# A change to a kernel

A Trainium2 kernel in Tile for eight cores. Each change is traced through the code before it is run; then its result is given, and at the end why.

## The inputs

From the reference program:

~~~python
D_MODEL = 1024
BATCH = 1
SEQ = 1024
DEPTH = 1
N_META = 16
HEAD_DIM = 64
N_Q_HEADS = 16
N_KV_HEADS = 4
GQA_GROUP = N_Q_HEADS // N_KV_HEADS
WINDOW = 128
SSM_WIDTH = D_MODEL
SSM_GROUP_CH = 16
SSM_GROUPS = SSM_WIDTH // SSM_GROUP_CH
SSM_STATE = 64
D_FF = -(-8 * D_MODEL // (3 * 256)) * 256
Q_W = N_Q_HEADS * HEAD_DIM
KV_W = N_KV_HEADS * HEAD_DIM
IN_COLS = Q_W + 2 * KV_W + SSM_WIDTH + 2 * D_MODEL
EPS = 1e-6
DT_MIN = 1e-3
DT_MAX = 1e-1
kernel_name = "hybrid_swa_sink_s5_gated_block"
_drawn_inputs = setup_float32
def setup_float32(seed: int = 0) -> dict:
    key = jax.random.key(0)
    ks = jax.random.split(key, 24)
    f32 = jnp.float32
    nrm = lambda k, shape, s: jax.random.normal(k, shape, f32) * s
    gain = lambda k, shape: 1.0 + 0.02 * jax.random.normal(k, shape, f32)
    n_idx = jnp.arange(SSM_STATE, dtype=f32)
    return {
        "x": nrm(ks[0], (BATCH, SEQ, D_MODEL), 1.0),
        "meta_tokens": nrm(ks[1], (N_META, D_MODEL), 1.0),
        "norm_mix": gain(ks[2], (DEPTH, D_MODEL)),
        "w_in": nrm(ks[3], (DEPTH, D_MODEL, IN_COLS), D_MODEL ** -0.5),
        "q_norm": gain(ks[4], (DEPTH, HEAD_DIM)),
        "k_norm": gain(ks[5], (DEPTH, HEAD_DIM)),
        "attn_sinks": nrm(ks[6], (DEPTH, N_Q_HEADS), 0.5),
        "lam_re": -0.5 + nrm(ks[7], (DEPTH, SSM_GROUPS, SSM_STATE), 0.01),
        "lam_im": math.pi * n_idx + nrm(ks[8], (DEPTH, SSM_GROUPS, SSM_STATE), 0.01),
        "log_dt": jax.random.uniform(ks[9], (DEPTH, SSM_GROUPS), f32, math.log(DT_MIN), math.log(DT_MAX)),
        "ssm_b_re": nrm(ks[10], (DEPTH, SSM_GROUPS, SSM_STATE, SSM_GROUP_CH), (2 * SSM_GROUP_CH) ** -0.5),
        "ssm_b_im": nrm(ks[11], (DEPTH, SSM_GROUPS, SSM_STATE, SSM_GROUP_CH), (2 * SSM_GROUP_CH) ** -0.5),
        "ssm_c_re": nrm(ks[12], (DEPTH, SSM_GROUPS, SSM_GROUP_CH, SSM_STATE), (2 * SSM_STATE) ** -0.5),
        "ssm_c_im": nrm(ks[13], (DEPTH, SSM_GROUPS, SSM_GROUP_CH, SSM_STATE), (2 * SSM_STATE) ** -0.5),
        "ssm_d": nrm(ks[14], (DEPTH, SSM_WIDTH), 1.0),
        "w_glu": nrm(ks[15], (DEPTH, SSM_WIDTH, 2 * D_MODEL), SSM_WIDTH ** -0.5),
        "attn_branch_norm": gain(ks[16], (DEPTH, D_MODEL)),
        "ssm_branch_norm": gain(ks[17], (DEPTH, D_MODEL)),
        "w_out": nrm(ks[18], (DEPTH, D_MODEL, D_MODEL), D_MODEL ** -0.5),
        "norm_ffn": gain(ks[19], (DEPTH, D_MODEL)),
        "w_ffn_in": nrm(ks[20], (DEPTH, D_MODEL, 2 * D_FF), D_MODEL ** -0.5),
        "w_ffn_out": nrm(ks[21], (DEPTH, D_FF, D_MODEL), D_FF ** -0.5),
    }
def setup_float32(seed=0):
    import zlib
    import numpy as np
    out = dict(_drawn_inputs(seed))
    spreads = {}
    factors = {'norm_mix': 2.837,
     'q_norm': 6.578,
     'k_norm': 5.64,
     'attn_sinks': 8.0,
     'lam_re': 8.0,
     'ssm_b_re': 2.708,
     'ssm_b_im': 2.736,
     'ssm_c_re': 2.701,
     'ssm_c_im': 2.689,
     'attn_branch_norm': 6.016,
     'ssm_branch_norm': 5.989,
     'norm_ffn': 4.592}
    for name, (base, spread) in spreads.items():
        noise = np.random.default_rng([zlib.crc32(name.encode()), seed]).standard_normal(out[name].shape)
        drawn = base * np.exp(spread * noise) if base else spread * noise
        out[name] = __import__('jax').numpy.asarray(drawn.astype(out[name].dtype))
    for name, factor in factors.items():
        out[name] = (out[name] * factor).astype(out[name].dtype)
    return out
def setup_inputs():
    return {k: jnp.asarray(v).astype(jnp.bfloat16) for k, v in setup_float32(0).items()}
~~~

## The kernel

This version passes the check below. Parts that the changes do not touch are left out, as marked.

~~~python
import math
import ml_dtypes
import numpy as np
from concourse import bass, mybir
from concourse import replica_groups as rg
BF = mybir.dt.bfloat16
F32 = mybir.dt.float32
I32 = mybir.dt.int32
ACTF = mybir.ActivationFunctionType
ALU = mybir.AluOpType
AX = mybir.AxisListType
ALL8 = ("core_a", "core_b", "hbm")
G8 = [list(range(8))]
EPS = 1e-6
NEG = -1e30
NB = 144
TWO_PI = 2.0 * math.pi
def input_shard_spec():
    g = (None, ALL8, None)
    g4 = (None, ALL8, None, None)
    return {
        "lam_re": g,
        "lam_im": g,
        "log_dt": (None, ALL8),
        "ssm_b_re": g4,
        "ssm_b_im": g4,
        "ssm_c_re": g4,
        "ssm_c_im": g4,
        "ssm_d": (None, ALL8),
        "w_ffn_out": (None, "hbm", None),
    }
def _consts():
    c = np.zeros((128, 808), np.float32)
    q = np.arange(128)[:, None]
# ... lines 35 to 47 left out
    return c.astype(ml_dtypes.bfloat16)
def _route(arm, rank):
    nid = arm.node_id_4 & 1
    src = rg.logical_to_physical_core_id(arm.logical, nid)
    dst = rg.logical_to_physical_core_id(arm.logical - arm.logical % 8 + rank, nid)
    pa = rg.CoreAddress.from_physical(dst)
    return dict(pid=pa.pnc, routing_id=pa.rid, dma_engine_mask=rg.get_dma_mask_from_physical(src, dst))
def mate(arm):
    return _route(arm, (arm.logical % 8) ^ 1)
def root(arm):
    nid = arm.node_id_4 & 1
    first = arm.logical - arm.logical % 8
    phys = [rg.logical_to_physical_core_id(first + r, nid) for r in range(8)]
    total = sum(bin(rg.get_dma_mask_from_physical(p, phys[0])).count("1") for p in phys)
    return _route(arm, 0), total
def kernel(tc, ins, outs):
    nc = tc.nc
    V, S, T, P, SY = nc.vector, nc.scalar, nc.tensor, nc.gpsimd, nc.sync
# ... lines 66 to 73 left out
    ftab = nc.inline_tensor(fl, name="ftab")
    pid_s = nc.sync.partition_id()
    pid_p = nc.gpsimd.partition_id()
# ... lines 77 to 82 left out
    ):
        def psum(tag, shape, dt=F32):
            return ps.tile(shape, dt, tag=tag, name=tag)
        def wchunk(shape, dt=BF):
            return wr.tile(shape, dt, tag="wr", name="wchunk")
        w_in_k = w_in[0].rearrange("(k p) c -> p k c", p=128)
        gate = []
        def load_cols(src_k, c0, n=512, split=4):
            t = wchunk([128, 8, n])
            m = 8 // split
            for b in range(split):
                ks = slice(b * m, b * m + m)
                d = SY.dma_start(out=t[:, ks, :], in_=src_k[:, ks, c0 : c0 + n])
                if gate:
                    tc.add_manual_dep(
                        d.ins, gate.pop().name,
                        mybir.DependencyInfo(mybir.DependencyClass.Sync, mybir.DependencyReason.DATA),
                        reason="the exchange goes first",
                    )
            return t
        xo = cst.tile([128, 1024], BF, name="xo")
        xp = cst.tile([128, 1024], BF, tag="xp", name="xp")
        xm = cst.tile([16, 1024], BF, name="xm")
        con = cst.tile([128, 808], BF, name="con")
        prm0 = cst.tile([8, 128], BF, name="prm0")
        prm = cst.tile([64, 128], BF, name="prm")
        ldt = cst.tile([64, 2], BF, name="ldt")
        V.memset(prm[:], 0.0)
        SY.dma_start(out=xo[:], in_=x[0, bass.ds(pid_s * 128, 128), :])
        S.dma_start(out=con[:], in_=ctab[:, :])
        S.dma_start(out=prm0[:], in_=ins["norm_mix"][0].rearrange("(a b) -> a b", a=8))
        P.dma_start(out=prm[16:20, :], in_=ins["lam_re"][0].rearrange("(i g) p -> i (g p)", i=4))
        P.dma_start(out=prm[20:24, :], in_=ins["lam_im"][0].rearrange("(i g) p -> i (g p)", i=4))
        S.dma_start(out=ldt[32:36, :], in_=ins["log_dt"][0].rearrange("(i g) -> i g", i=4))
        S.dma_start(out=prm[24:25, :], in_=ins["ssm_d"][:, :])
        for r, nm in ((25, "q_norm"), (26, "k_norm")):
            P.dma_start(
                out=prm[r : r + 1, :].rearrange("a (u d) -> a u d", u=2),
                in_=ins[nm][:, :].unsqueeze(1).broadcast_to((1, 2, 64)),
            )
        P.dma_start(out=prm[27:28, :], in_=ftab[bass.ds(pid_p, 1), :])
        S.dma_start(out=xm[:], in_=ins["meta_tokens"][:, :])
        wu = [load_cols(w_in_k, 1536 + 512 * c) for c in range(2)]
        bq = [cst.tile([128, 4, 16], BF, name=f"bq{r}") for r in range(2)]
        cd = [cst.tile([128, 2, 64], BF, name=f"cd{r}") for r in range(2)]
        for r, sfx in enumerate(("re", "im")):
            (P, S)[r].dma_start(
                out=bq[r][:], in_=ins["ssm_b_" + sfx][0].rearrange("(i g) p c -> (g p) i c", i=4)
            )
            (P, S)[r].dma_start(
# ... lines 133 to 136 left out
        SY.dma_start(out=xp[:], in_=x[0, bass.ds(((pid_s + 7) % 8) * 128, 128), :])
        wum = cst.tile([128, 8, 128], BF, name="wum")
        SY.dma_start(out=wum[:], in_=w_in_k[:, :, bass.ds(pid_s * 128 + 1536, 128)])
        snk = cst.tile([1, 16], BF, name="snk")
        P.dma_start(out=snk[:], in_=ins["attn_sinks"][:, :])
        wq = [load_cols(w_in_k, 512 * c) for c in range(2)]
        ident = con[:, 0:128]
        n9 = con[:, 648:657]
        nb = con[:, 657:801]
        idf = cst.tile([128, 128], F32, name="idf")
        V.tensor_copy(idf[:], ident)
        mhalf = cst.tile([128, 16], F32, name="mhalf")
        V.memset(mhalf[:], -0.5)
        def rsqrt(dst, src, eps):
            shp = list(dst.shape)
            v = wk.tile([128, 16], F32, tag="rs_v", name="rs_v")[: shp[0], : shp[1]]
            P.tensor_scalar(v, src, eps, None, ALU.add)
            P.tensor_tensor(dst, v, mhalf[: shp[0], : shp[1]], ALU.pow)
        junk = cst.tile([128, 272], BF, name="junk")
        junk2 = cst.tile([128, 1024], BF, name="junk2")
        pc0 = psum("tp", [128, 8], BF)
        T.transpose(pc0[:], prm0[:], ident[:8, :8])
        gmixt = cst.tile([128, 8], F32, name="gmixt")
        V.tensor_scalar(gmixt[:], pc0[:], 32.0, None, ALU.mult)
        gmix = gmixt[:]
        def norm_T(xt, parts, name):
            ss = cst.tile([128, 1], F32, name="ss" + name)
            S.activation(junk2[:parts, :], xt[:parts, :], ACTF.Square, accum_out=ss[:parts, :])
            rs = cst.tile([128, 1], F32, name="rs" + name)
            rsqrt(rs[:parts, :], ss[:parts, :], 1024 * EPS)
            dgs = cst.tile([128, 2, 128], BF, name="dgs" + name)
            dh, dl = dgs[:parts, 0, :parts], dgs[:parts, 1, :parts]
            V.tensor_scalar(dh, ident[:parts, :parts], rs[:parts, :], None, ALU.mult)
            V.scalar_tensor_tensor(dl, ident[:parts, :parts], rs[:parts, :], dh, ALU.mult, ALU.subtract)
            dst = cst.tile([128, 8, parts], BF, name="xT" + name)
            for c in range(2):
                pt = psum("mm", [128, 4, 128])
                for k in range(4):
                    kk = c * 4 + k
                    for d, dg_ in ((0, dh), (1, dl)):
                        T.matmul(
                            pt[:, k, :parts], lhsT=xt[:parts, kk * 128 : kk * 128 + 128], rhs=dg_,
                            start=(d == 0), stop=(d == 1),
                        )
                V.tensor_tensor(
                    dst[:, c * 4 : c * 4 + 4, :], pt[:, :, :parts],
                    gmix[:, c * 4 : c * 4 + 4].unsqueeze(2).broadcast_to((128, 4, parts)), ALU.mult,
                )
            return dst
        xoT = norm_T(xo, 128, "o")
        us = cst.tile([128, 8, 8, 16], BF, tag="s5", name="us")
        for c2 in range(2):
            pu = psum("mm", [128, 4, 128])
            for c in range(4):
                for k in range(8):
# ... lines 192 to 198 left out
            for c in range(4):
                (S.copy if c % 2 else V.tensor_copy)(
                    us[:, c2 * 4 + c, :, :], pu[:, c, :].rearrange("p (b i) -> p i b", i=8)
                )
        u9 = cst.tile([128, 9, 8, 16], BF, name="u9")
        uT = u9[:, 1:9]
        with tc.collective(replica_groups=G8, shared_outs=[uT], sems=1) as cc:
            (recv,) = cc.sems
            inc = cc.remote_dma_broadcast_einops(
# ... lines 208 to 216 left out
        for nm in ("attn_branch_norm", "ssm_branch_norm", "norm_ffn"):
            t = cst.tile([128, 1024], BF, name="gv" + nm)
            SY.dma_start(out=t[:], in_=ins[nm][0:1, :].broadcast_to((128, 1024)))
            gvs.append(t)
        V.tensor_copy(
            prm[32:36, :].rearrange("i (g p) -> i g p", g=2),
            ldt[32:36, :].unsqueeze(2).broadcast_to((4, 2, 64)),
        )
        pcp = psum("tp", [128, 64], BF)
        T.transpose(pcp[:], prm[:], ident[:64, :64])
        pc = cst.tile([128, 64], F32, name="pc")
        V.tensor_copy(pc[:], pcp[:])
        gg = cst.tile([128, 1], F32, name="gg")
        V.tensor_scalar(gg[:], pc[:, 25:26], pc[:, 26:27], None, ALU.mult)
        lr, li = pc[:, 16:20], pc[:, 20:24]
        dt_ = cst.tile([128, 4], F32, name="dt_")
        S.activation(dt_[:], pc[:, 32:36], ACTF.Exp)
        lrdt = cst.tile([128, 4], F32, name="lrdt")
        V.tensor_tensor(lrdt[:], lr, dt_[:], ALU.mult)
        fcy = cst.tile([128, 4], F32, name="fcy")
        V.scalar_tensor_tensor(fcy[:], li, 1.0 / TWO_PI, dt_[:], ALU.mult, ALU.mult)
        def trig(f4, nvec, n, nm):
            ph = cst.tile([128, 2, 4, n], F32, tag="s1", name="ph")
            ki = cst.tile([128, 2, 4, n], I32, tag="s2", name="ki")
            V.tensor_tensor(
                ph[:, 0], f4.unsqueeze(2).broadcast_to((128, 4, n)),
                nvec.unsqueeze(1).broadcast_to((128, 4, n)), ALU.mult,
            )
            V.tensor_scalar(ph[:, 1], ph[:, 0], 0.25, None, ALU.add)
            V.tensor_copy(ki[:], ph[:])
            V.tensor_tensor(ph[:], ph[:], ki[:], ALU.subtract)
            sc = cst.tile([128, 2, 4, n], F32, tag="s4" if nm == "B" else "sc9", name="sc" + nm)
            S.activation(sc[:], ph[:], ACTF.Sin, scale=6.283184)
            return ph, sc
        ph9, sc9 = trig(fcy[:], n9, 9, "9")
        f8 = cst.tile([128, 4], F32, name="f8")
        V.tensor_copy(f8[:], ph9[:, 0, :, 8])
        _, scB = trig(f8[:], nb, NB, "B")
        mag = cst.tile([128, 4, 9], F32, name="mag")
        V.tensor_tensor(
            mag[:], lrdt[:].unsqueeze(2).broadcast_to((128, 4, 9)),
            n9.unsqueeze(1).broadcast_to((128, 4, 9)), ALU.mult,
        )
        S.activation(mag[:], mag[:], ACTF.Exp)
        pw = cst.tile([128, 2, 4, 9], F32, name="pw")
        V.tensor_tensor(pw[:], sc9[:], mag[:].unsqueeze(1).broadcast_to((128, 2, 4, 9)), ALU.mult)
        r8 = cst.tile([128, 4, 2, NB], F32, tag="s3", name="r8")
        V.tensor_copy(
            r8[:].rearrange("p i r b -> p i (r b)"), mag[:, :, 8:9].broadcast_to((128, 4, 2 * NB))
        )
        V.memset(r8[:, :, :, 0:1], 0.0)
        t4 = [cst.tile([128, 4], F32, name=f"t4{i}") for i in range(6)]
        nr, den, fr, fi, ta, tb = [t[:] for t in t4]
        ni = pw[:, 0, :, 1]
        V.tensor_scalar(nr, pw[:, 1, :, 1], -1.0, None, ALU.add)
        V.tensor_tensor(ta, lr, lr, ALU.mult)
        V.tensor_tensor(tb, li, li, ALU.mult)
        V.tensor_tensor(den, ta, tb, ALU.add)
        V.reciprocal(den, den)
        V.tensor_tensor(ta, nr, lr, ALU.mult)
        V.tensor_tensor(tb, ni, li, ALU.mult)
        V.tensor_tensor(ta, ta, tb, ALU.add)
        V.tensor_tensor(fr, ta, den, ALU.mult)
        V.tensor_tensor(ta, ni, lr, ALU.mult)
        V.tensor_tensor(tb, nr, li, ALU.mult)
        V.tensor_tensor(ta, ta, tb, ALU.subtract)
        V.tensor_tensor(fi, ta, den, ALU.mult)
        bb = cst.tile([128, 2, 4, 16], F32, name="bb")
        tq = [cst.tile([128, 4, 16], F32, name=f"tq{i}") for i in range(4)]
        frb = fr.unsqueeze(2).broadcast_to((128, 4, 16))
        fib = fi.unsqueeze(2).broadcast_to((128, 4, 16))
        P.tensor_tensor(tq[0][:], bq[0][:], frb, ALU.mult)
        P.tensor_tensor(tq[1][:], bq[1][:], fib, ALU.mult)
        P.tensor_tensor(tq[2][:], bq[1][:], frb, ALU.mult)
        P.tensor_tensor(tq[3][:], bq[0][:], fib, ALU.mult)
        P.tensor_tensor(bb[:, 0], tq[0][:], tq[1][:], ALU.subtract)
        P.tensor_tensor(bb[:, 1], tq[2][:], tq[3][:], ALU.add)
        ct = cst.tile([128, 2, 4, 16], F32, name="ct")
        for r in range(2):
            pt = psum("tp", [128, 4, 2, 16], BF)
            T.transpose(
                pt[:].rearrange("p i g c -> p (i g c)"), cd[r][:].rearrange("p a b -> p (a b)"), ident
            )
            for g in range(2):
                V.tensor_copy(ct[64 * g : 64 * g + 64, r], pt[64 * g : 64 * g + 64, :, g, :])
        def powers_times(mat, nt, nm, neg_im):
            d = cst.tile([128, 2, nt, 4, 2, 16], BF, tag="s1" if nm == "b" else "s2", name="pd" + nm)
            P.memset(d[:], 0.0)
            pr = pw[:, 1, :, 0:nt].rearrange("p i t -> p t i").unsqueeze(3).broadcast_to((128, nt, 4, 16))
            pi = pw[:, 0, :, 0:nt].rearrange("p i t -> p t i").unsqueeze(3).broadcast_to((128, nt, 4, 16))
            mr = mat[:, 0].unsqueeze(1).broadcast_to((128, nt, 4, 16))
            mi = mat[:, 1].unsqueeze(1).broadcast_to((128, nt, 4, 16))
            q = [wk.tile([128, 9, 4, 16], F32, tag="pq", name="pq", bufs=4)[:, :nt] for i in range(4)]
            V.tensor_tensor(q[0], pr, mr, ALU.mult)
            V.tensor_tensor(q[1], pi, mi, ALU.mult)
            P.tensor_tensor(q[2], pi, mr, ALU.mult)
            P.tensor_tensor(q[3], pr, mi, ALU.mult)
            for g in range(2):
                sl = slice(64 * g, 64 * g + 64)
                V.tensor_tensor(d[sl, 0, :, :, g, :], q[0][sl], q[1][sl], ALU.subtract)
                if neg_im:
                    for t in range(nt):
                        pass
                    V.scalar_tensor_tensor(
                        d[sl, 1, :, :, g, :].rearrange("p t i c -> p (t i) c"),
                        q[2][sl].rearrange("p t i c -> p (t i) c"), -1.0,
                        q[3][sl].rearrange("p t i c -> p (t i) c"), ALU.mult, ALU.subtract,
                    )
                else:
                    V.tensor_tensor(d[sl, 1, :, :, g, :], q[2][sl], q[3][sl], ALU.add)
            return d
        bd = powers_times(bb, 8, "b", False)
        cad = powers_times(ct, 9, "c", True)
        lb = cst.tile([128, 2, 8, 128], BF, tag="s5", name="lb")
        for r in range(2):
            pt = psum("tp", [128, 8, 128], BF)
            for t in range(8):
                T.transpose(pt[:, t, :], bd[:, r, t].rearrange("p i g c -> p (i g c)"), ident)
            (S.copy if r else V.tensor_copy)(lb[:, r], pt[:])
        pkt = psum("tp", [128, 8, 32])
        for i in range(4):
            for r in range(2):
                T.matmul(
                    pkt[32 * i : 32 * i + 32, :, :],
                    lhsT=bd[:, r, 0, i].rearrange("p g c -> p (g c)"),
                    rhs=cad[:, r, 0:8, i].rearrange("p t g c -> p t (g c)"),
                    start=(r == 0),
                    stop=(r == 1),
                    tile_position=(0, 32 * i),
                )
        kbd = cst.tile([128, 8, 128], BF, name="kbd")
        P.memset(kbd[:], 0.0)
        for i in range(4):
            V.tensor_copy(kbd[32 * i : 32 * i + 32, :, 32 * i : 32 * i + 32], pkt[32 * i : 32 * i + 32])
        dg = cst.tile([128, 128], BF, name="dg")
        V.tensor_scalar(dg[:], ident, pc[:, 24:25], None, ALU.mult)
        xmT = norm_T(xm, 16, "m")
        xpT = norm_T(xp, 128, "p")
        um = u9[:, 0]
        V.memset(um, 0.0)
        pum = psum("mm", [128, 16])
        for k in range(8):
            T.matmul(pum[:], lhsT=wum[:, k, :], rhs=xmT[:, k, :], start=(k == 0), stop=(k == 7))
        V.tensor_copy(um[:, :, 14:16], pum[:].rearrange("p (b i) -> p i b", i=8))
        kT = cst.tile([128, 2, 4, 272], BF, tag="s6", name="kT")
        vs = []
        for nm, xt, parts, c0 in (("p", xpT, 128, 0), ("o", xoT, 128, 128), ("m", xmT, 16, 256)):
# ... lines 364 to 366 left out
            v = cst.tile([parts, 256], BF, name="v" + nm)
            S.copy(v[:], pk[:, 256:512])
            vs.append(v)
            ksq = wk.tile([128, 256], F32, tag="ksq", name="ksq")[:parts, :]
            S.activation(ksq, pk[:, 0:256], ACTF.Square)
            kss = wk.tile([128, 4], F32, tag="kss", name="kss")[:parts, :]
            V.tensor_reduce(kss, ksq.rearrange("p (h d) -> p h d", h=4), AX.X, ALU.add)
            krs = wk.tile([128, 4], F32, tag="krs", name="krs")[:parts, :]
            rsqrt(krs, kss, 64 * EPS)
            kn = wk.tile([128, 4, 2, 64], F32, tag="pq", bufs=4, name="kn")[:parts]
# ... lines 377 to 390 left out
            V.scalar_tensor_tensor(
                kT[:, 1, :, c0 : c0 + parts], pt[:, :, :parts], gg[:], kh, ALU.mult, ALU.subtract
            )
        vp, vo, vm = vs
        pvm = psum("tp", [64, 256], F32)
        T.matmul(pvm[:], lhsT=con[0:16, 384:448], rhs=vm[:], start=True, stop=True)
        vbd = cst.tile([64, 2, 4, 4, 64], BF, name="vbd")
        P.memset(vbd[:], 0.0)
        pv4 = pvm[:].rearrange("p (v d) -> p v d", v=4)
        for g in range(2):
            V.tensor_tensor(
                vbd[:, g, :, 2 * g : 2 * g + 2, :],
                pv4.unsqueeze(2).broadcast_to((64, 4, 2, 64)),
                con[0:64, 512 + 2 * g : 514 + 2 * g].unsqueeze(1).unsqueeze(3).broadcast_to((64, 4, 2, 64)),
                ALU.mult,
            )
        qT = cst.tile([128, 2, 8, 128], BF, name="qT")
        qsq = cst.tile([128, 8, 128], BF, tag="qz", name="qsq")
# ... lines 409 to 425 left out
        qrs = cst.tile([128, 16], F32, name="qrs")
        qss = cst.tile([128, 16], F32, name="qss")
        V.tensor_copy(qss[:], pss[:])
        rsqrt(qrs[:], qss[:], EPS)
        nqrs = cst.tile([128, 16], F32, name="nqrs")
# ... lines 431 to 433 left out
        sink = cst.tile([128, 16], F32, name="sink")
        V.tensor_copy(sink[:], psk[:])
        nsink = cst.tile([128, 16], F32, name="nsink")
        V.tensor_scalar(nsink[:], psk[:], -1.0, None, ALU.mult)
        mask = cst.tile([128, 272], BF, name="mask")
        V.memset(mask[:, 256:272], 0.0)
        V.tensor_scalar(mask[:, 0:128], con[:, 128:256], pc[:, 27:28], None, ALU.add)
        V.tensor_copy(mask[:, 128:256], con[:, 256:384])
        st = cst.tile([128, 4, 2, NB], BF, name="st")
        for i in range(4):
            rows = slice(32 * i, 32 * i + 32)
            px = psum("sc", [128, 2, NB])
            for r in range(2):
                for j in range(8):
# ... lines 448 to 453 left out
            m1 = wk.tile([128, 2, NB], F32, tag="m1", name="m1")
            m2 = wk.tile([128, 2, NB], F32, tag="m2", name="m2")
            xr = wk.tile([128, 2, NB], F32, tag="xr", name="xr")
# ... lines 457 to 460 left out
            ws = wk.tile([128, 2, NB], F32, tag="ws", name="ws")
# ... lines 462 to 465 left out
            m3 = wk.tile([128, 2, NB], F32, tag="m1", name="m3")
            m4 = wk.tile([128, 2, NB], F32, tag="m2", name="m4")
# ... lines 468 to 471 left out
        zs = cst.tile([128, 8, 128], BF, tag="qz", name="zs")
# ... lines 473 to 502 left out
        zT = cst.tile([128, 8, 128], BF, name="zT")
        with tc.collective(replica_groups=G8, shared_outs=[zT[:]], sems=1) as cc:
            (recv,) = cc.sems
            inc = cc.remote_dma_broadcast_einops(
# ... lines 507 to 509 left out
        sg = cst.tile([128, 4, 512], BF, name="sg")
        def gate_cols(c):
            pg = psum("mm", [128, 512])
            for k in range(8):
                T.matmul(pg[:], lhsT=xoT[:, k, :], rhs=wg[c][:, k, :], start=(k == 0), stop=(k == 7))
            th = wk.tile([128, 512], BF, tag="th", name="th")
            S.activation(th[:], pg[:], ACTF.Tanh, scale=0.5)
            g1 = wk.tile([128, 512], BF, tag="g1", name="g1")
            gvc = gvs[c // 2][:, (c % 2) * 512 : (c % 2) * 512 + 512]
            P.tensor_tensor(g1[:], th[:], gvc, ALU.mult)
            P.tensor_tensor(sg[:, c, :], g1[:], gvc, ALU.add)
        attn = cst.tile([128, 16, 64], BF, tag="xp", name="attn")
        nm_ = cst.tile([128, 16], F32, name="nm_")
        sm_ = cst.tile([128, 16], F32, name="sm_")
        ass = cst.tile([128, 4], F32, name="ass")
        mgss = cst.tile([128, 2, 1024], BF, tag="s3", name="mgss")
        mg, ssm = mgss[:, 0], mgss[:, 1]
        for kv in range(4):
            pall = wk.tile([128, 4, 272], BF, tag="pall", name="pall")
# ... lines 529 to 547 left out
            pT = wk.tile([128, 4, 2, 128], BF, tag="pT", name="pT")
# ... lines 549 to 553 left out
            pm = wk.tile([128, 4, 16], BF, tag="pm", name="pm")
# ... lines 555 to 557 left out
            pmT = wk.tile([64, 128], BF, tag="pmT", name="pmT")
            V.tensor_copy(pmT[:], ptm[:])
            po = psum("acc", [128, 4, 64])
            def meta_values(g):
                T.matmul(
                    po[:].rearrange("p h d -> p (h d)"), lhsT=pmT[:],
                    rhs=vbd[:, g, kv].rearrange("p h d -> p (h d)"),
                    start=(g == 0), stop=(g == 1),
                )
# ... lines 567 to 574 left out
            es = wk.tile([128, 4], F32, tag="es", name="es")
# ... lines 576 to 589 left out
        def row_scale(parts_, eps, mul, name):
            n = parts_.shape[-1]
            tot = cst.tile([128, 1], F32, name=name + "t")
            if n == 2:
                P.tensor_tensor(tot[:], parts_[:, 0:1], parts_[:, 1:2], ALU.add)
            else:
                V.tensor_reduce(tot[:], parts_[:], AX.X, ALU.add)
            r = cst.tile([128, 1], F32, name=name + "r")
            rsqrt(r[:], tot[:], eps)
            d = cst.tile([128, 128], BF, name=name + "d")
            V.tensor_scalar(d[:], ident, r[:], mul, ALU.mult, ALU.mult)
            return d
# ... lines 602 to 604 left out
        sss = cst.tile([128, 2], F32, name="sss")
        for hf in range(2):
# ... lines 607 to 609 left out
            th = wk.tile([128, 512], BF, tag="th", name="th")
# ... lines 611 to 619 left out
        def scaled_T(terms, name, tag):
            dst = cst.tile([128, 8, 128], BF, tag=tag, name=name)
# ... lines 622 to 635 left out
        h1 = cst.tile([128, 1024], F32, tag="s1", name="h1")
        hb = cst.tile([128, 1024], BF, tag="s5", name="hb")
        hss = cst.tile([128, 2], F32, name="hss")
# ... lines 639 to 648 left out
        hx = cst.tile([128, 8, 128], BF, name="hx")
# ... lines 650 to 656 left out
        for c in range(6):
# ... lines 658 to 666 left out
            for m in range(n):
# ... lines 668 to 676 left out
                sl = wk.tile([128, 2, 128], BF, tag="sl", name="sl")
# ... lines 678 to 681 left out
        for kc in range(3):
# ... lines 683 to 686 left out
            wfo.append(t)
        def ffn_out(w_, c):
            po = psum("acc", [128, 512])
            for k in range(11):
                T.matmul(
                    po[:], lhsT=aT[:, k, w_, :], rhs=wfo[k // 4][:, k % 4, c * 512 : c * 512 + 512],
                    start=(k == 0), stop=(k == 10),
                )
            return po
        spob = cst.tile([128, 4, 512], BF, tag="s2", name="spob")
        sp, ob = [spob[:, c] for c in range(2)], [spob[:, 2 + c] for c in range(2)]
        rp = [cst.tile([128, 512], BF, name=f"rp{c}") for c in range(2)]
# ... lines 699 to 728 left out
~~~

## The check

Each version is built for the chip and then run in the instruction-level simulator with its race detector on. The run must end, and the outputs must be finite and agree with the reference within bounds. A version can fail by a data race, a semaphore race, a deadlock, NaN or inf, wrong values, a read of memory that it has not written, or a refusal by the build. The simulator fills memory that was never written with NaN and refuses most reads of bytes that still belong to an earlier tile. Tile gives a tile its slot at its first write; tiles of one tag take their slots in the order in which the code first writes them, while other ready work may be reordered; a deadlock over slots is found when the kernel is built.

## Change 1, to the kernel above

~~~diff
--- before.py
+++ after.py
@@ -14,6 +14,7 @@
 EPS = 1e-6
 NEG = -1e30
 NB = 144
+WARM = 14
 TWO_PI = 2.0 * math.pi
 def input_shard_spec():
     g = (None, ALL8, None)
@@ -105,24 +106,33 @@
         xm = cst.tile([16, 1024], BF, name="xm")
         con = cst.tile([128, 808], BF, name="con")
         prm0 = cst.tile([8, 128], BF, name="prm0")
-        prm = cst.tile([64, 128], BF, name="prm")
+        prma = cst.tile([64, 128], BF, name="prma")
+        prmb = cst.tile([8, 128], BF, name="prmb")
         ldt = cst.tile([64, 2], BF, name="ldt")
-        V.memset(prm[:], 0.0)
+        V.memset(prma[:], 0.0)
+        V.memset(prmb[:], 0.0)
+        P.dma_start(out=prma[0:4, :], in_=ins["lam_re"][0].rearrange("(i g) p -> i (g p)", i=4))
         SY.dma_start(out=xo[:], in_=x[0, bass.ds(pid_s * 128, 128), :])
         S.dma_start(out=con[:], in_=ctab[:, :])
+        P.dma_start(out=prma[4:8, :], in_=ins["lam_im"][0].rearrange("(i g) p -> i (g p)", i=4))
         S.dma_start(out=prm0[:], in_=ins["norm_mix"][0].rearrange("(a b) -> a b", a=8))
-        P.dma_start(out=prm[16:20, :], in_=ins["lam_re"][0].rearrange("(i g) p -> i (g p)", i=4))
-        P.dma_start(out=prm[20:24, :], in_=ins["lam_im"][0].rearrange("(i g) p -> i (g p)", i=4))
-        S.dma_start(out=ldt[32:36, :], in_=ins["log_dt"][0].rearrange("(i g) -> i g", i=4))
-        S.dma_start(out=prm[24:25, :], in_=ins["ssm_d"][:, :])
-        for r, nm in ((25, "q_norm"), (26, "k_norm")):
+        P.dma_start(out=ldt[32:36, :], in_=ins["log_dt"][0].rearrange("(i g) -> i g", i=4))
+        P.dma_start(out=prmb[0:1, :], in_=ins["ssm_d"][:, :])
+        for r, nm in ((1, "q_norm"), (2, "k_norm")):
             P.dma_start(
-                out=prm[r : r + 1, :].rearrange("a (u d) -> a u d", u=2),
+                out=prmb[r : r + 1, :].rearrange("a (u d) -> a u d", u=2),
                 in_=ins[nm][:, :].unsqueeze(1).broadcast_to((1, 2, 64)),
             )
-        P.dma_start(out=prm[27:28, :], in_=ftab[bass.ds(pid_p, 1), :])
-        S.dma_start(out=xm[:], in_=ins["meta_tokens"][:, :])
+        P.dma_start(out=prmb[3:4, :], in_=ftab[bass.ds(pid_p, 1), :])
+        pdb = cst.tile([128, 2, 8, 4, 2, 16], BF, tag="s1", name="pdb")
+        pdc = cst.tile([128, 2, 9, 4, 2, 16], BF, tag="s2", name="pdc")
+        kbd = cst.tile([128, 8, 128], BF, name="kbd")
+        vbd = cst.tile([64, 2, 4, 4, 64], BF, name="vbd")
+        V.memset(pdb[:], 0.0)
+        V.memset(pdc[:], 0.0)
+        P.memset(kbd[:], 0.0)
         wu = [load_cols(w_in_k, 1536 + 512 * c) for c in range(2)]
+        SY.dma_start(out=xm[:], in_=ins["meta_tokens"][:, :])
         bq = [cst.tile([128, 4, 16], BF, name=f"bq{r}") for r in range(2)]
         cd = [cst.tile([128, 2, 64], BF, name=f"cd{r}") for r in range(2)]
         for r, sfx in enumerate(("re", "im")):
@@ -151,7 +161,7 @@
             shp = list(dst.shape)
             v = wk.tile([128, 16], F32, tag="rs_v", name="rs_v")[: shp[0], : shp[1]]
             P.tensor_scalar(v, src, eps, None, ALU.add)
-            P.tensor_tensor(dst, v, mhalf[: shp[0], : shp[1]], ALU.pow)
+            return P.tensor_tensor(dst, v, mhalf[: shp[0], : shp[1]], ALU.pow).ins
         junk = cst.tile([128, 272], BF, name="junk")
         junk2 = cst.tile([128, 1024], BF, name="junk2")
         pc0 = psum("tp", [128, 8], BF)
@@ -159,30 +169,38 @@
         gmixt = cst.tile([128, 8], F32, name="gmixt")
         V.tensor_scalar(gmixt[:], pc0[:], 32.0, None, ALU.mult)
         gmix = gmixt[:]
+        last = {}
         def norm_T(xt, parts, name):
             ss = cst.tile([128, 1], F32, name="ss" + name)
-            S.activation(junk2[:parts, :], xt[:parts, :], ACTF.Square, accum_out=ss[:parts, :])
+            last["act"] = S.activation(
+                junk2[:parts, :], xt[:parts, :], ACTF.Square, accum_out=ss[:parts, :]
+            ).ins
             rs = cst.tile([128, 1], F32, name="rs" + name)
-            rsqrt(rs[:parts, :], ss[:parts, :], 1024 * EPS)
+            last["pool"] = rsqrt(rs[:parts, :], ss[:parts, :], 1024 * EPS)
             dgs = cst.tile([128, 2, 128], BF, name="dgs" + name)
             dh, dl = dgs[:parts, 0, :parts], dgs[:parts, 1, :parts]
             V.tensor_scalar(dh, ident[:parts, :parts], rs[:parts, :], None, ALU.mult)
-            V.scalar_tensor_tensor(dl, ident[:parts, :parts], rs[:parts, :], dh, ALU.mult, ALU.subtract)
+            last["dve"] = V.scalar_tensor_tensor(
+                dl, ident[:parts, :parts], rs[:parts, :], dh, ALU.mult, ALU.subtract
+            ).ins
             dst = cst.tile([128, 8, parts], BF, name="xT" + name)
             for c in range(2):
                 pt = psum("mm", [128, 4, 128])
                 for k in range(4):
                     kk = c * 4 + k
                     for d, dg_ in ((0, dh), (1, dl)):
-                        T.matmul(
+                        last["pe"] = T.matmul(
                             pt[:, k, :parts], lhsT=xt[:parts, kk * 128 : kk * 128 + 128], rhs=dg_,
                             start=(d == 0), stop=(d == 1),
-                        )
+                        ).ins
                 V.tensor_tensor(
                     dst[:, c * 4 : c * 4 + 4, :], pt[:, :, :parts],
                     gmix[:, c * 4 : c * 4 + 4].unsqueeze(2).broadcast_to((128, 4, parts)), ALU.mult,
                 )
             return dst
+        warm = psum("acc", [128, 512])
+        for k in range(WARM):
+            T.matmul(warm[:], lhsT=ident, rhs=con[:, 128:640], start=True, stop=True)
         xoT = norm_T(xo, 128, "o")
         us = cst.tile([128, 8, 8, 16], BF, tag="s5", name="us")
         for c2 in range(2):
@@ -197,7 +215,7 @@
                         stop=(k == 7),
                     )
             for c in range(4):
-                (S.copy if c % 2 else V.tensor_copy)(
+                S.copy(
                     us[:, c2 * 4 + c, :, :], pu[:, c, :].rearrange("p (b i) -> p i b", i=8)
                 )
         u9 = cst.tile([128, 9, 8, 16], BF, name="u9")
@@ -218,138 +236,140 @@
             t = cst.tile([128, 1024], BF, name="gv" + nm)
             SY.dma_start(out=t[:], in_=ins[nm][0:1, :].broadcast_to((128, 1024)))
             gvs.append(t)
-        V.tensor_copy(
-            prm[32:36, :].rearrange("i (g p) -> i g p", g=2),
-            ldt[32:36, :].unsqueeze(2).broadcast_to((4, 2, 64)),
-        )
-        pcp = psum("tp", [128, 64], BF)
-        T.transpose(pcp[:], prm[:], ident[:64, :64])
-        pc = cst.tile([128, 64], F32, name="pc")
-        V.tensor_copy(pc[:], pcp[:])
-        gg = cst.tile([128, 1], F32, name="gg")
-        V.tensor_scalar(gg[:], pc[:, 25:26], pc[:, 26:27], None, ALU.mult)
-        lr, li = pc[:, 16:20], pc[:, 20:24]
-        dt_ = cst.tile([128, 4], F32, name="dt_")
-        S.activation(dt_[:], pc[:, 32:36], ACTF.Exp)
-        lrdt = cst.tile([128, 4], F32, name="lrdt")
-        V.tensor_tensor(lrdt[:], lr, dt_[:], ALU.mult)
-        fcy = cst.tile([128, 4], F32, name="fcy")
-        V.scalar_tensor_tensor(fcy[:], li, 1.0 / TWO_PI, dt_[:], ALU.mult, ALU.mult)
-        def trig(f4, nvec, n, nm):
-            ph = cst.tile([128, 2, 4, n], F32, tag="s1", name="ph")
-            ki = cst.tile([128, 2, 4, n], I32, tag="s2", name="ki")
+        with tc.issue_after(last["dve"]), tc.issue_after(last["pool"]), tc.issue_after(last["act"]), tc.issue_after(last["pe"]):
+            V.tensor_copy(
+                prma[32:36, :].rearrange("i (g p) -> i g p", g=2),
+                ldt[32:36, :].unsqueeze(2).broadcast_to((4, 2, 64)),
+            )
+            pca = cst.tile([128, 64], F32, name="pca")
+            pcp = psum("tp", [128, 64], BF)
+            T.transpose(pcp[:], prma[:], ident[:64, :64])
+            V.tensor_copy(pca[:], pcp[:])
+            pcb = cst.tile([128, 8], F32, name="pcb")
+            pcp = psum("tp", [128, 8], BF)
+            T.transpose(pcp[:], prmb[:], ident[:8, :8])
+            V.tensor_copy(pcb[:], pcp[:])
+            gg = cst.tile([128, 1], F32, name="gg")
+            V.tensor_scalar(gg[:], pcb[:, 1:2], pcb[:, 2:3], None, ALU.mult)
+            lr, li = pca[:, 0:4], pca[:, 4:8]
+            dt_ = cst.tile([128, 4], F32, name="dt_")
+            S.activation(dt_[:], pca[:, 32:36], ACTF.Exp)
+            lrdt = cst.tile([128, 4], F32, name="lrdt")
+            V.tensor_tensor(lrdt[:], lr, dt_[:], ALU.mult)
+            fcy = cst.tile([128, 4], F32, name="fcy")
+            V.scalar_tensor_tensor(fcy[:], li, 1.0 / TWO_PI, dt_[:], ALU.mult, ALU.mult)
+            def trig(f4, nvec, n, nm):
+                ph = cst.tile([128, 2, 4, n], F32, tag="s6", name="ph")
+                ki = cst.tile([128, 2, 4, n], I32, tag="sg", name="ki")
+                V.tensor_tensor(
+                    ph[:, 0], f4.unsqueeze(2).broadcast_to((128, 4, n)),
+                    nvec.unsqueeze(1).broadcast_to((128, 4, n)), ALU.mult,
+                )
+                V.tensor_scalar(ph[:, 1], ph[:, 0], 0.25, None, ALU.add)
+                V.tensor_copy(ki[:], ph[:])
+                V.tensor_tensor(ph[:], ph[:], ki[:], ALU.subtract)
+                sc = cst.tile([128, 2, 4, n], F32, tag="s4" if nm == "B" else "sc9", name="sc" + nm)
+                S.activation(sc[:], ph[:], ACTF.Sin, scale=6.283184)
+                return ph, sc
+            ph9, sc9 = trig(fcy[:], n9, 9, "9")
+            f8 = cst.tile([128, 4], F32, name="f8")
+            V.tensor_copy(f8[:], ph9[:, 0, :, 8])
+            _, scB = trig(f8[:], nb, NB, "B")
+            mag = cst.tile([128, 4, 9], F32, name="mag")
             V.tensor_tensor(
-                ph[:, 0], f4.unsqueeze(2).broadcast_to((128, 4, n)),
-                nvec.unsqueeze(1).broadcast_to((128, 4, n)), ALU.mult,
-            )
-            V.tensor_scalar(ph[:, 1], ph[:, 0], 0.25, None, ALU.add)
-            V.tensor_copy(ki[:], ph[:])
-            V.tensor_tensor(ph[:], ph[:], ki[:], ALU.subtract)
-            sc = cst.tile([128, 2, 4, n], F32, tag="s4" if nm == "B" else "sc9", name="sc" + nm)
-            S.activation(sc[:], ph[:], ACTF.Sin, scale=6.283184)
-            return ph, sc
-        ph9, sc9 = trig(fcy[:], n9, 9, "9")
-        f8 = cst.tile([128, 4], F32, name="f8")
-        V.tensor_copy(f8[:], ph9[:, 0, :, 8])
-        _, scB = trig(f8[:], nb, NB, "B")
-        mag = cst.tile([128, 4, 9], F32, name="mag")
-        V.tensor_tensor(
-            mag[:], lrdt[:].unsqueeze(2).broadcast_to((128, 4, 9)),
-            n9.unsqueeze(1).broadcast_to((128, 4, 9)), ALU.mult,
-        )
-        S.activation(mag[:], mag[:], ACTF.Exp)
-        pw = cst.tile([128, 2, 4, 9], F32, name="pw")
-        V.tensor_tensor(pw[:], sc9[:], mag[:].unsqueeze(1).broadcast_to((128, 2, 4, 9)), ALU.mult)
-        r8 = cst.tile([128, 4, 2, NB], F32, tag="s3", name="r8")
-        V.tensor_copy(
-            r8[:].rearrange("p i r b -> p i (r b)"), mag[:, :, 8:9].broadcast_to((128, 4, 2 * NB))
-        )
-        V.memset(r8[:, :, :, 0:1], 0.0)
-        t4 = [cst.tile([128, 4], F32, name=f"t4{i}") for i in range(6)]
-        nr, den, fr, fi, ta, tb = [t[:] for t in t4]
-        ni = pw[:, 0, :, 1]
-        V.tensor_scalar(nr, pw[:, 1, :, 1], -1.0, None, ALU.add)
-        V.tensor_tensor(ta, lr, lr, ALU.mult)
-        V.tensor_tensor(tb, li, li, ALU.mult)
-        V.tensor_tensor(den, ta, tb, ALU.add)
-        V.reciprocal(den, den)
-        V.tensor_tensor(ta, nr, lr, ALU.mult)
-        V.tensor_tensor(tb, ni, li, ALU.mult)
-        V.tensor_tensor(ta, ta, tb, ALU.add)
-        V.tensor_tensor(fr, ta, den, ALU.mult)
-        V.tensor_tensor(ta, ni, lr, ALU.mult)
-        V.tensor_tensor(tb, nr, li, ALU.mult)
-        V.tensor_tensor(ta, ta, tb, ALU.subtract)
-        V.tensor_tensor(fi, ta, den, ALU.mult)
-        bb = cst.tile([128, 2, 4, 16], F32, name="bb")
-        tq = [cst.tile([128, 4, 16], F32, name=f"tq{i}") for i in range(4)]
-        frb = fr.unsqueeze(2).broadcast_to((128, 4, 16))
-        fib = fi.unsqueeze(2).broadcast_to((128, 4, 16))
-        P.tensor_tensor(tq[0][:], bq[0][:], frb, ALU.mult)
-        P.tensor_tensor(tq[1][:], bq[1][:], fib, ALU.mult)
-        P.tensor_tensor(tq[2][:], bq[1][:], frb, ALU.mult)
-        P.tensor_tensor(tq[3][:], bq[0][:], fib, ALU.mult)
-        P.tensor_tensor(bb[:, 0], tq[0][:], tq[1][:], ALU.subtract)
-        P.tensor_tensor(bb[:, 1], tq[2][:], tq[3][:], ALU.add)
-        ct = cst.tile([128, 2, 4, 16], F32, name="ct")
-        for r in range(2):
-            pt = psum("tp", [128, 4, 2, 16], BF)
-            T.transpose(
-                pt[:].rearrange("p i g c -> p (i g c)"), cd[r][:].rearrange("p a b -> p (a b)"), ident
-            )
-            for g in range(2):
-                V.tensor_copy(ct[64 * g : 64 * g + 64, r], pt[64 * g : 64 * g + 64, :, g, :])
-        def powers_times(mat, nt, nm, neg_im):
-            d = cst.tile([128, 2, nt, 4, 2, 16], BF, tag="s1" if nm == "b" else "s2", name="pd" + nm)
-            P.memset(d[:], 0.0)
-            pr = pw[:, 1, :, 0:nt].rearrange("p i t -> p t i").unsqueeze(3).broadcast_to((128, nt, 4, 16))
-            pi = pw[:, 0, :, 0:nt].rearrange("p i t -> p t i").unsqueeze(3).broadcast_to((128, nt, 4, 16))
-            mr = mat[:, 0].unsqueeze(1).broadcast_to((128, nt, 4, 16))
-            mi = mat[:, 1].unsqueeze(1).broadcast_to((128, nt, 4, 16))
-            q = [wk.tile([128, 9, 4, 16], F32, tag="pq", name="pq", bufs=4)[:, :nt] for i in range(4)]
-            V.tensor_tensor(q[0], pr, mr, ALU.mult)
-            V.tensor_tensor(q[1], pi, mi, ALU.mult)
-            P.tensor_tensor(q[2], pi, mr, ALU.mult)
-            P.tensor_tensor(q[3], pr, mi, ALU.mult)
-            for g in range(2):
-                sl = slice(64 * g, 64 * g + 64)
-                V.tensor_tensor(d[sl, 0, :, :, g, :], q[0][sl], q[1][sl], ALU.subtract)
-                if neg_im:
-                    for t in range(nt):
-                        pass
-                    V.scalar_tensor_tensor(
-                        d[sl, 1, :, :, g, :].rearrange("p t i c -> p (t i) c"),
-                        q[2][sl].rearrange("p t i c -> p (t i) c"), -1.0,
-                        q[3][sl].rearrange("p t i c -> p (t i) c"), ALU.mult, ALU.subtract,
+                mag[:], lrdt[:].unsqueeze(2).broadcast_to((128, 4, 9)),
+                n9.unsqueeze(1).broadcast_to((128, 4, 9)), ALU.mult,
+            )
+            S.activation(mag[:], mag[:], ACTF.Exp)
+            pw = cst.tile([128, 2, 4, 9], F32, name="pw")
+            V.tensor_tensor(pw[:], sc9[:], mag[:].unsqueeze(1).broadcast_to((128, 2, 4, 9)), ALU.mult)
+            r8 = cst.tile([128, 4, 2, NB], F32, tag="s3", name="r8")
+            P.tensor_copy(
+                r8[:].rearrange("p i r b -> p i (r b)"), mag[:, :, 8:9].broadcast_to((128, 4, 2 * NB))
+            )
+            P.memset(r8[:, :, :, 0:1], 0.0)
+            t4 = [cst.tile([128, 4], F32, name=f"t4{i}") for i in range(6)]
+            nr, den, fr, fi, ta, tb = [t[:] for t in t4]
+            ni = pw[:, 0, :, 1]
+            V.tensor_scalar(nr, pw[:, 1, :, 1], -1.0, None, ALU.add)
+            V.tensor_tensor(ta, lr, lr, ALU.mult)
+            V.tensor_tensor(tb, li, li, ALU.mult)
+            V.tensor_tensor(den, ta, tb, ALU.add)
+            V.reciprocal(den, den)
+            V.tensor_tensor(ta, nr, lr, ALU.mult)
+            V.tensor_tensor(tb, ni, li, ALU.mult)
+            V.tensor_tensor(ta, ta, tb, ALU.add)
+            V.tensor_tensor(fr, ta, den, ALU.mult)
+            V.tensor_tensor(ta, ni, lr, ALU.mult)
+            V.tensor_tensor(tb, nr, li, ALU.mult)
+            V.tensor_tensor(ta, ta, tb, ALU.subtract)
+            V.tensor_tensor(fi, ta, den, ALU.mult)
+            bb = cst.tile([128, 2, 4, 16], F32, name="bb")
+            tq = [cst.tile([128, 4, 16], F32, name=f"tq{i}") for i in range(4)]
+            frb = fr.unsqueeze(2).broadcast_to((128, 4, 16))
+            fib = fi.unsqueeze(2).broadcast_to((128, 4, 16))
+            P.tensor_tensor(tq[0][:], bq[0][:], frb, ALU.mult)
+            P.tensor_tensor(tq[1][:], bq[1][:], fib, ALU.mult)
+            P.tensor_tensor(tq[2][:], bq[1][:], frb, ALU.mult)
+            P.tensor_tensor(tq[3][:], bq[0][:], fib, ALU.mult)
+            P.tensor_tensor(bb[:, 0], tq[0][:], tq[1][:], ALU.subtract)
+            P.tensor_tensor(bb[:, 1], tq[2][:], tq[3][:], ALU.add)
+            ct = cst.tile([128, 2, 4, 16], F32, name="ct")
+            for r in range(2):
+                pt = psum("tp", [128, 4, 2, 16], BF)
+                T.transpose(
+                    pt[:].rearrange("p i g c -> p (i g c)"), cd[r][:].rearrange("p a b -> p (a b)"), ident
+                )
+                for g in range(2):
+                    V.tensor_copy(ct[64 * g : 64 * g + 64, r], pt[64 * g : 64 * g + 64, :, g, :])
+            def powers_times(mat, nt, nm, neg_im):
+                d = pdb if nm == "b" else pdc
+                pr = pw[:, 1, :, 0:nt].rearrange("p i t -> p t i").unsqueeze(3).broadcast_to((128, nt, 4, 16))
+                pi = pw[:, 0, :, 0:nt].rearrange("p i t -> p t i").unsqueeze(3).broadcast_to((128, nt, 4, 16))
+                mr = mat[:, 0].unsqueeze(1).broadcast_to((128, nt, 4, 16))
+                mi = mat[:, 1].unsqueeze(1).broadcast_to((128, nt, 4, 16))
+                q = [wk.tile([128, 9, 4, 16], F32, tag="pq", name="pq", bufs=4)[:, :nt] for i in range(4)]
+                V.tensor_tensor(q[0], pr, mr, ALU.mult)
+                V.tensor_tensor(q[1], pi, mi, ALU.mult)
+                P.tensor_tensor(q[2], pi, mr, ALU.mult)
+                P.tensor_tensor(q[3], pr, mi, ALU.mult)
+                for g in range(2):
+                    sl = slice(64 * g, 64 * g + 64)
+                    V.tensor_tensor(d[sl, 0, :, :, g, :], q[0][sl], q[1][sl], ALU.subtract)
+                    if neg_im:
+                        for t in range(nt):
+                            pass
+                        V.scalar_tensor_tensor(
+                            d[sl, 1, :, :, g, :].rearrange("p t i c -> p (t i) c"),
+                            q[2][sl].rearrange("p t i c -> p (t i) c"), -1.0,
+                            q[3][sl].rearrange("p t i c -> p (t i) c"), ALU.mult, ALU.subtract,
+                        )
+                    else:
+                        V.tensor_tensor(d[sl, 1, :, :, g, :], q[2][sl], q[3][sl], ALU.add)
+                return d
+            bd = powers_times(bb, 8, "b", False)
+            cad = powers_times(ct, 9, "c", True)
+            lb = cst.tile([128, 2, 8, 128], BF, tag="s5", name="lb")
+            for r in range(2):
+                pt = psum("tp", [128, 8, 128], BF)
+                for t in range(8):
+                    T.transpose(pt[:, t, :], bd[:, r, t].rearrange("p i g c -> p (i g c)"), ident)
+                (S.copy if r else V.tensor_copy)(lb[:, r], pt[:])
+            pkt = psum("tp", [128, 8, 32])
+            for i in range(4):
+                for r in range(2):
+                    T.matmul(
+                        pkt[32 * i : 32 * i + 32, :, :],
+                        lhsT=bd[:, r, 0, i].rearrange("p g c -> p (g c)"),
+                        rhs=cad[:, r, 0:8, i].rearrange("p t g c -> p t (g c)"),
+                        start=(r == 0),
+                        stop=(r == 1),
+                        tile_position=(0, 32 * i),
                     )
-                else:
-                    V.tensor_tensor(d[sl, 1, :, :, g, :], q[2][sl], q[3][sl], ALU.add)
-            return d
-        bd = powers_times(bb, 8, "b", False)
-        cad = powers_times(ct, 9, "c", True)
-        lb = cst.tile([128, 2, 8, 128], BF, tag="s5", name="lb")
-        for r in range(2):
-            pt = psum("tp", [128, 8, 128], BF)
-            for t in range(8):
-                T.transpose(pt[:, t, :], bd[:, r, t].rearrange("p i g c -> p (i g c)"), ident)
-            (S.copy if r else V.tensor_copy)(lb[:, r], pt[:])
-        pkt = psum("tp", [128, 8, 32])
-        for i in range(4):
-            for r in range(2):
-                T.matmul(
-                    pkt[32 * i : 32 * i + 32, :, :],
-                    lhsT=bd[:, r, 0, i].rearrange("p g c -> p (g c)"),
-                    rhs=cad[:, r, 0:8, i].rearrange("p t g c -> p t (g c)"),
-                    start=(r == 0),
-                    stop=(r == 1),
-                    tile_position=(0, 32 * i),
-                )
-        kbd = cst.tile([128, 8, 128], BF, name="kbd")
-        P.memset(kbd[:], 0.0)
-        for i in range(4):
-            V.tensor_copy(kbd[32 * i : 32 * i + 32, :, 32 * i : 32 * i + 32], pkt[32 * i : 32 * i + 32])
-        dg = cst.tile([128, 128], BF, name="dg")
-        V.tensor_scalar(dg[:], ident, pc[:, 24:25], None, ALU.mult)
+            for i in range(4):
+                V.tensor_copy(kbd[32 * i : 32 * i + 32, :, 32 * i : 32 * i + 32], pkt[32 * i : 32 * i + 32])
+            dg = cst.tile([128, 128], BF, name="dg")
+            V.tensor_scalar(dg[:], ident, pcb[:, 0:1], None, ALU.mult)
         xmT = norm_T(xm, 16, "m")
         xpT = norm_T(xp, 128, "p")
         um = u9[:, 0]
@@ -394,8 +414,6 @@
         vp, vo, vm = vs
         pvm = psum("tp", [64, 256], F32)
         T.matmul(pvm[:], lhsT=con[0:16, 384:448], rhs=vm[:], start=True, stop=True)
-        vbd = cst.tile([64, 2, 4, 4, 64], BF, name="vbd")
-        P.memset(vbd[:], 0.0)
         pv4 = pvm[:].rearrange("p (v d) -> p v d", v=4)
         for g in range(2):
             V.tensor_tensor(
@@ -437,7 +455,7 @@
         V.tensor_scalar(nsink[:], psk[:], -1.0, None, ALU.mult)
         mask = cst.tile([128, 272], BF, name="mask")
         V.memset(mask[:, 256:272], 0.0)
-        V.tensor_scalar(mask[:, 0:128], con[:, 128:256], pc[:, 27:28], None, ALU.add)
+        V.tensor_scalar(mask[:, 0:128], con[:, 128:256], pcb[:, 3:4], None, ALU.add)
         V.tensor_copy(mask[:, 128:256], con[:, 256:384])
         st = cst.tile([128, 4, 2, NB], BF, name="st")
         for i in range(4):
@@ -507,7 +525,7 @@
                 zT[:], zs[:], remote_sem=recv, rearrange="R P S F -> S P R F"
             )
             cc.wait_inc(recv, inc, acquire=[zT[:]])
-        sg = cst.tile([128, 4, 512], BF, name="sg")
+        sg = cst.tile([128, 4, 512], BF, tag="sg", name="sg")
         def gate_cols(c):
             pg = psum("mm", [128, 512])
             for k in range(8):
~~~

### Trace

1. Hunks in order.
   - `WARM = 14` is a new constant.
   - Loads: `prm` splits into `prma` [64,128] and `prmb` [8,128], `ldt` and `xm` change queue, and `pdb` (tag `s1`), `pdc` (`s2`), `kbd` and `vbd` are declared early with three memsets.
   - `rsqrt` returns an instruction, and `norm_T` fills `last`.
   - 14 warm matmuls go into a PSUM tile of tag `acc`.
   - `us` is now evacuated by `S.copy` only.
   - The parameter block moves under four `tc.issue_after`. `pc` becomes `pca`/`pcb`, `ph` goes to `s6`, `ki` to `sg`, and `r8` to the Pool engine.
   - `vbd`'s declaration and `P.memset(vbd[:], 0.0)` leave their old place.
   - `mask` reads `pcb[:, 3:4]`.
   - `sg` gets tag `sg`.

2. `prma`/`prmb` row maps. `lam_re` goes to rows 0-3, `lam_im` to 4-7, and the step sizes to 32-35 by the Vector copy, which starts at partition 32 on both sides. After the transpose, `lr = pca[:, 0:4]`, `li = pca[:, 4:8]`, and `Exp` reads `pca[:, 32:36]`; these agree. `prmb` has `ssm_d` in 0, `q_norm` in 1, `k_norm` in 2, and the flag in 3. The readers are `pcb[:, 0:1]` for `dg`, 1 and 2 for `gg`, and 3 for `mask`; these agree. Are the remaining rows defined? `V.memset(prma[:], 0.0)` and `V.memset(prmb[:], 0.0)` cover them. Both memsets precede the DMAs in the code, and Tile orders the overlapping writes.

3. Transposes. `pcp` is written twice under tag `tp`, as bf16 [128,64] and then [128,8]. Each is copied out by `V.tensor_copy` before the name is reused, and each transpose has a square identity of its row count (64 and 8). The printed code keeps no reader of `pc` or `prm`. Left-out lines could hold one, which cannot be judged here.

4. Warm matmuls. `warm` is [128,512] fp32, 2048 bytes, one bank. The operands `ident` = `con[:, 0:128]` and `con[:, 128:640]` (512 columns) are covered by `S.dma_start(out=con[:], ...)`. Each matmul is `start=True, stop=True`, so the first, eighth and fourteenth all overwrite. Nothing reads `warm`. Its slot is released after the last matmul, and `po` takes tag `acc` much later. The matmuls are on one engine, whose matmuls the Trainium skill (PSUM) states complete in program order. No hang follows.

5. `us`. All four `S.copy` calls per `c2` cover `c` = 0..3, so `us[:, 0..7]` is fully written: first trip chunk 0, last trip chunk 7. ScalarE may read PSUM.

6. Tags. `s1` now holds `pdb` (2·8·4·2·16·2 = 4096 bytes), then `h1` (4096). `s2` holds `pdc` (4608), then `spob` (4096). `s6` holds `ph9` (288), `phB` (4608), then `kT` (4352). `sg` holds `ki9`, `kiB` (4608), then `sg` (4096). Could a slot wait form a cycle? `phB`'s first write needs `ph9` released. `ph9`'s last readers are the `sc9` activation and `V.tensor_copy(f8[:], ph9[:, 0, :, 8])`, both written before `phB`, and `phB` itself depends on `f8`. `kT` comes after `scB`'s activation, and `sg` after both `ki` readers. The order is acyclic.

7. Space. `s1` loses 512 bytes, `s6` gains 256 and `sg` gains 512, with small gains elsewhere. The total cannot be formed from the printed lines.

8. `issue_after`. `last["dve"]`, `["pool"]`, `["act"]` and `["pe"]` are instructions from `norm_T(xo, 128, "o")`. Those instructions depend on `xo`, `con` and `prm0`, not on anything inside the block. The edges therefore point only backwards in the code.

9. `r8` on Pool. `mag` and `r8` are SBUF fp32, so no PSUM operand reaches GpSimd. The copy is followed by `P.memset(r8[:, :, :, 0:1], 0.0)` on the same partitions. Core k serves its own sixteen partitions in both, and the overlap is tracked by Tile.

10. Zero fills of block-diagonal tiles. For each, which elements are written later, and which are read?
   - `pdb`/`pdc`: the products fill only partitions of half `g` at index `g`. The cross halves come from `V.memset(pdb[:], 0.0)` and `V.memset(pdc[:], 0.0)`. Closed.
   - `kbd`: `pkt` copies fill four 32×32 diagonals per tap, and `P.memset(kbd[:], 0.0)` remains in the load hunk. Closed.
   - `vbd`: the load hunk has `vbd = cst.tile([64, 2, 4, 4, 64], BF, name="vbd")`, followed by the memsets of `pdb`, `pdc` and `kbd`, then `wu = [...]`. No memset names `vbd`. The later hunk deletes both the tile line and `P.memset(vbd[:], 0.0)`.

11. Follow `vbd`. The only printed writer left is the loop into `vbd[:, g, :, 2 * g : 2 * g + 2, :]`. At g=0 it writes head slots 0 and 1 of `vbd[:, 0]` for all four kv. At g=1 it writes slots 2 and 3 of `vbd[:, 1]`. Per partition the tile has 2·4·4·64 = 2048 elements, of which 1024 are written. Slots 2-3 of `vbd[:, 0]` and 0-1 of `vbd[:, 1]` have no writer.

12. Reader: `meta_values(g)` takes `rhs=vbd[:, g, kv].rearrange("p h d -> p (h d)")`, 256 columns across all four slots on 64 partitions. At kv=0, g=0, columns 128-255 are unwritten; at g=1, columns 0-127. The same holds at kv=2 and kv=3. The left-out lines between are unchanged context, and the old code relied on the deleted memset for these zeros. Every schedule reaches this read if `meta_values` is called; the call itself lies in left-out lines 567-574.

13. Nature of the failure. The default tag of `vbd` is its own, so the bytes are not covered by another `cst` tile's write. They are therefore memory never written, which the simulator fills with NaN. Through the matmul every `po` column would receive one unwritten operand: columns 128-255 from g=0, 0-127 from g=1. If the read itself were not reported, `po`, and `attn` after it, would turn NaN.

14. Remaining places. `xm` moves to the sync queue, still before `norm_T(xm, 16, "m")`. The `mask` column is closed in step 2.

15. Forecast: the lost zero fill of `vbd` is the one certain fault and is met in the attention loop at kv=0. The likely report is a read of never-written memory, with NaN from the same bytes as the near alternative. No race, slot cycle or illegal operand found above precedes it.

Verdict before the run: it reads memory that it has not written, or goes out of bounds (chance of passing: 3 in 100).

### Result

The version read memory that it had not written, or went out of bounds.

~~~text
concourse.bass_interp.WorkerFailure: Worker process crashed during simulation: 1 (exit code 1), 2 (exit code 1), 3 (exit code 1), 4 (exit code 1), 5 (exit code 1), 6 (exit code 1), 7 (exit code 1), 8 (exit code 1)
Worker 1 raised RuntimeError: Attempt to read data for sbuf tensor vbd_133 (id: 17) accessed memory that's partially uninitialized
(The other workers' errors are in this exception's `raised`, and on stderr.)
~~~

## Trying a fix

Steps 10 to 13 found this fault. The message names `vbd_133` as partially uninitialized: 1024 of its 2048 elements per partition have no writer once `P.memset(vbd[:], 0.0)` is gone. The repair has to supply that zero fill, placed beside the early `P.memset(kbd[:], 0.0)`, where the change gathers such fills.

~~~diff
--- before.py
+++ after.py
@@ -132,4 +132,5 @@
         V.memset(pdc[:], 0.0)
         P.memset(kbd[:], 0.0)
+        P.memset(vbd[:], 0.0)
         wu = [load_cols(w_in_k, 1536 + 512 * c) for c in range(2)]
         SY.dma_start(out=xm[:], in_=ins["meta_tokens"][:, :])
~~~

The memset writes all 2048 elements on 64 partitions before the two masked products, which Tile orders after it, so `rhs=vbd[:, g, kv]` finds zeros in the other slots. `vbd` keeps its own tag and size, so neither space nor slot order changes. What remains is a second fault that the crash hid: a late race around the exchange, a left-out reader, or values out of bounds. That risk looks small. Chance of passing: 88 in 100.

The patched version passed the check.

The pass confirms that the missing fill was this version's only fault for the check; the patched version was not run on a chip. The patch cures the fault, because it writes the zeros that the matmul's operand needs. It keeps the early zero fills and every other part of the change. The Pool queue gains one early memset, as the change intended for `kbd`. The printed code shows no other place to mend.

## Why change 1 failed

The rule that decides the case comes from the message: most reads of partly unwritten SBUF are refused, this one of `vbd` among them. Before the change, `P.memset(vbd[:], 0.0)` stood directly after the tile's declaration and before the loop that fills half of it.

On a chip (not run) the code settles that the values would be harmed: stale bytes in the off-diagonal slots would be multiplied by `pmT` and accumulated into `po`, unless those bytes happened to be zero.

The trace in hindsight. The forecast was right. Steps 10 to 12 decided it and hold, as do step 6's 4096, 4608, 288 and 4352 bytes and step 13's default-tag claim. Step 8 lists `prm0` beside `xo` and `con`, but it is not a data input: none of the four recorded instructions reads a value that comes from `prm0`, which enters through `gmix` only in the unrecorded `V.tensor_tensor`. The last matmul could still depend on it through a wait for a slot of tag `mm`, whose number of slots is not printed. The conclusion that the edges point backwards stands. Step 12 left the call of `meta_values` to omitted lines; the message supports that `vbd` is read, though it names no instruction. Step 13's open choice between a reported read and NaN is settled: the read was reported. Step 7's unformed space total and step 6's slot order are settled for this checker, since a program was built and simulated. Step 3's doubt about an unseen reader of `pc` or `prm` is settled in the same way: the patched version, in which neither name is defined, passed.

To carry over. When zero fills of block-diagonal tiles are moved to an earlier place, look for each deleted memset's replacement by tile name. Where there is none, compare the elements that the remaining writers cover with those that are read; a fill is needed if some element that is read has no other writer before that read.
